# A change to a kernel

A Trainium2 kernel in Tile. Each change is traced through the code before it is run; then its result is given, and at the end why.

## The inputs

From the reference program:

~~~python
D_MODEL = 1024
BATCH = 1
SEQ = 256
DEPTH = 2
D_FF = 2816
GDN_HEADS = 8
GDN_DK = 128
GDN_DV = 128
CONV_K = 4
CHUNK = 64
MLA_HEADS = 8
Q_LORA = 384
KV_LORA = 256
QK_NOPE = 128
QK_ROPE = 64
V_HEAD = 128
ROPE_THETA = 10000.0
Q_BLOCK = 128
EPS = 1e-6
N_MOD = 9
GDN_QK = GDN_HEADS * GDN_DK
GDN_V = GDN_HEADS * GDN_DV
GDN_CONV_C = 2 * GDN_QK + GDN_V
MLA_QK = QK_NOPE + QK_ROPE
IN_SIZES = (GDN_CONV_C, GDN_V, GDN_HEADS, GDN_HEADS, Q_LORA, KV_LORA, QK_ROPE, D_MODEL, D_MODEL)
N_IN = GDN_CONV_C + GDN_V + 2 * GDN_HEADS + Q_LORA + KV_LORA + QK_ROPE + 2 * D_MODEL
GRID_W = 64
CTX_LEN = 256
N_MIXERS = 3
SSD_D_INNER = 2 * D_MODEL
SSD_HEAD_DIM = 64
SSD_N_HEADS = SSD_D_INNER // SSD_HEAD_DIM
SSD_N_GROUPS = 4
SSD_D_STATE = 128
SSD_CONV_W = 5
SSD_CHUNK = 128
SSD_GN = SSD_N_GROUPS * SSD_D_STATE
SSD_CONV_DIM = SSD_D_INNER + 2 * SSD_GN
SSD_IN_DIM = SSD_D_INNER + SSD_CONV_DIM + 2 * SSD_N_HEADS
POOL_WINDOWS = (2, 4, 8, 16)
POOL_GROUPS = 4
HY_ORDER = 2
def setup_inputs(seed=0):
    out = dict(first_inputs(seed))
    for name, value in second_inputs(seed + 1).items():
        if name != "x":
            out[name + "_2"] = value
    return out
def setup_inputs(seed=0):
    import zlib
    import numpy as np
    out = dict(_drawn_inputs(seed))
    spreads = {}
    factors = {'ada_b': 2.724,
     'mla_q_lat_gain': 8.0,
     'mla_kv_lat_gain': 4.514,
     'mla_q_norm': 8.0,
     'mla_k_norm': 8.0,
     'ctx_2': 3.927,
     'c_ctx_2': 3.368,
     'ssd_conv_b_2': 8.0,
     'ssd_d_2': 6.351,
     'ssd_norm_g_2': 13.66,
     'pool_b_2': 33.154,
     'pool_scale_2': 7.406}
    for name, (base, spread) in spreads.items():
        noise = np.random.default_rng([zlib.crc32(name.encode()), seed]).standard_normal(out[name].shape)
        drawn = base * np.exp(spread * noise) if base else spread * noise
        out[name] = __import__('jax').numpy.asarray(drawn.astype(out[name].dtype))
    for name, factor in factors.items():
        out[name] = (out[name] * factor).astype(out[name].dtype)
    return out
~~~

## The kernel

This version passes the check below. Parts that the changes do not touch are left out, as marked.

~~~python
import math
from contextlib import ExitStack
import numpy as np
import concourse.bass as bass
import concourse.tile as tile
from concourse import mybir
from concourse._compat import with_exitstack
F32 = mybir.dt.float32
R32 = mybir.dt.float32r
I32 = mybir.dt.int32
AF = mybir.ActivationFunctionType
ALU = mybir.AluOpType
AX = mybir.AxisListType
PSUM = bass.MemoryType.PSUM
P = 128
D = 1024
S = 256
NT = 2
FF = 2816
KD = D // P
EPS = 1e-6
CI = {}
# ... lines 23 to 40 left out
    def box(n, w):
        pos = np.arange(n)
        hi = np.minimum(pos + (w - w // 2), n)
        lo = np.maximum(pos - w // 2, 0)
        k = np.arange(n)[None]
        return ((k >= lo[:, None]) & (k < hi[:, None])).astype(np.float64), (hi - lo).astype(np.float64)
# ... lines 47 to 53 left out
CONSTS = const_array()
POOLQ = pool_array()
@with_exitstack
def block_kernel(ctx, tc, A, out, stop=None, skip=()):
    nc = tc.nc
    V, G, T = nc.vector, nc.gpsimd, nc.tensor
    ACT = nc.scalar
    cst = ctx.enter_context(tc.tile_pool(name="cst", bufs=1))
    rawp = ctx.enter_context(tc.tile_pool(name="rawp", bufs=4))
    hip = ctx.enter_context(tc.tile_pool(name="hip", bufs=5))
    lop = ctx.enter_context(tc.tile_pool(name="lop", bufs=5))
    hTp = ctx.enter_context(tc.tile_pool(name="hTp", bufs=1))
    pgp = ctx.enter_context(tc.tile_pool(name="pgp", bufs=41))
    adp = ctx.enter_context(tc.tile_pool(name="adp", bufs=2))
    acp = ctx.enter_context(tc.tile_pool(name="acp", bufs=1))
    gtp = ctx.enter_context(tc.tile_pool(name="gtp", bufs=2))
    smp = ctx.enter_context(tc.tile_pool(name="smp", bufs=2))
    psp = ctx.enter_context(tc.tile_pool(name="psp", bufs=4, space=PSUM))
    LAG, HELD, DEEP = 1, 3, 5
    names = [0]
    def nm(s):
        names[0] += 1
        return f"{s}_{names[0]}"
    def ps():
        return psp.tile([P, 512], F32, tag="ps", name=nm("ps"))
    def mmb():
        return psp.tile([P, 512], F32, tag="mm", name=nm("mm"))
    def pg(dt=F32):
        return pgp.tile([P, 512], dt, tag="pg", name=nm("pg"))
    def small(n, dt=F32, tag="sm", bufs=None):
        return smp.tile([P, n], dt, tag=f"{tag}{n}", name=nm(tag), **({"bufs": bufs} if bufs else {}))
    load = nc.sync.dma_start
    con = cst.tile([P, CONSTS.shape[1]], F32, name="con")
    load(con[:, 0:P], A["consts"][:, 0:P])
    def C(n):
        a, w = CI[n]
        return con[:, a:a + w]
    ident, ones = C("ident"), C("ones")
    xres = cst.tile([P, NT, D], F32, name="xres")
    def x(t, h):
        return xres[:, t, h * 512:(h + 1) * 512]
    def rows_load(srcs):
        st = pg()
        at = 0
        for a in srcs:
            load(st[at:at + a.shape[0], 0:P], a)
            at += a.shape[0]
        return st, at
    def rows_put(name, loaded):
        st, n = loaded
        t = cst.tile([P, n], F32, name=name)
        q = ps()
        T.transpose(q[:, 0:n], st[0:n, 0:P], ident[0:n, 0:n])
        V.tensor_copy(t, q[:, 0:n])
        return t
    def bcast_row(name, ap):
        t = cst.tile([P, ap.shape[-1]], F32, name=name)
        load(t, ap.partition_broadcast(P))
        return t
    def r128(ap):
        return ap.rearrange("(k p) -> k p", p=P)
    def rr(ap):
        return ap.rearrange("l (k p) -> (l k) p", p=P)
    first_key = (0, 0) if "first" not in skip else (1, 0)
    cond = cst.tile([P, 24], F32, name="cond")
# ... lines 119 to 121 left out
    gain, adab = {}, {}
    def vectors():
        if adab:
            return
        l_vecs = rows_load([r128(A["c"][0]), r128(A["c_2"][0]), r128(A["c_ctx_2"]), rr(A["norm_ffn1"]), rr(A["norm_mix"]),
                            rr(A["norm_ffn2"]), A["norm_g_2"].rearrange("l n (k p) -> (l n k) p", p=P)])
        l_first = l_adab(*first_key)
        vecs = rows_put("vecs", l_vecs)
        for b in (0, 1, 2):
            if b != first_key[0]:
                ACT.activation(cond[:, 8 * b:8 * b + 8], vecs[:, 8 * b:8 * b + 8], AF.Silu)
        gain.update({(0, l, s): vecs[:, 24 + 16 * s + 8 * l: 32 + 16 * s + 8 * l] for l in range(2) for s in range(3)})
        gain.update({(1, l, s): vecs[:, 72 + 24 * l + 8 * s: 80 + 24 * l + 8 * s] for l in range(2) for s in range(3)})
        adab[first_key] = rows_put("adab0", l_first)
    def h4(ap):
        return ap.rearrange("p (h d) -> p h d", d=P)
    def h8(ap):
        return ap.rearrange("p (h d) -> p h d", d=64)
    def bc(ap, d=P):
        return ap.unsqueeze(2).to_broadcast([P, ap.shape[1], d])
    def bcm(ap, n):
        return ap.unsqueeze(1).to_broadcast([P, n, ap.shape[1]])
    SL = [slice(h * P, (h + 1) * P) for h in range(4)]
# ... lines 145 to 147 left out
        V.tensor_scalar(out=v, in0=in_, scalar1=-0.5 * scale, scalar2=-0.5 * eps, op0=ALU.mult, op1=ALU.add)
        V.tensor_scalar(out=i, in0=v.bitcast(I32), scalar1=1, scalar2=None, op0=ALU.logical_shift_right)
        V.tensor_scalar(out=y.bitcast(I32), in0=i, scalar1=-1, scalar2=0x5F3759DF - 0x400000 + 0x40000000, op0=ALU.mult, op1=ALU.add)
# ... lines 151 to 157 left out
    def softplus(o, xin, n):
        e, z, z2, q = (small(n, tag=f"sp{i}", bufs=1) for i in range(4))
        V.scalar_tensor_tensor(out=e, in0=xin, scalar=-1.0, in1=xin, op0=ALU.mult, op1=ALU.min)
        ACT.activation(e, e, AF.Exp)
        V.tensor_scalar(out=z, in0=e, scalar1=2.0, scalar2=None, op0=ALU.add)
# ... lines 163 to 165 left out
        V.tensor_scalar(out=q, in0=z2, scalar1=2.0 / 17, scalar2=2.0 / 15, op0=ALU.mult, op1=ALU.add)
# ... lines 167 to 170 left out
        V.scalar_tensor_tensor(out=q, in0=q, scalar=2.0, in1=z, op0=ALU.add, op1=ALU.mult)
        V.scalar_tensor_tensor(out=o, in0=xin, scalar=0.0, in1=q, op0=ALU.max, op1=ALU.add)
    def T4(o, src):
        for sl in SL[0:src.shape[1] // P]:
            T.transpose(o[:, sl], src[:, sl], ident)
    def split(src):
        n = src.shape[1]
        hi, lo = pg(R32), pg(R32)
        ACT.copy(hi[:, 0:n], src)
        V.tensor_sub(lo[:, 0:n], src, hi[:, 0:n])
        return hi, lo
    def blocks_T(src):
        n = src.shape[1]
        q = ps()
        T4(q, src)
        hi, lo = split(q[:, 0:n])
        return [(hi[:, sl], lo[:, sl]) for sl in SL[0:n // P]]
# ... lines 188 to 190 left out
    def defer(n, fn):
        pending.append([n, fn])
    def flush():
        while pending:
            pending.pop(0)[1]()
    def tick():
        due = []
        for e in pending:
            e[0] -= 1
            if e[0] <= 0:
                due.append(e)
        for e in due:
            pending.remove(e)
            e[1]()
        if background and background[0][0] <= stage[0]:
            if next(background[0][1], StopIteration) is StopIteration:
                background.pop(0)
    def need(gen):
        while any(g_ is gen for _, g_ in background):
            if next(background[0][1], StopIteration) is StopIteration:
                background.pop(0)
    last = {}
    turn = [0]
    NOSYNC = mybir.DependencyInfo(mybir.DependencyClass.NoSync, mybir.DependencyReason.DATA)
    def in_order(kind, ins):
        ins = ins.ins
        if kind in last:
            tc.add_manual_dep(ins, last[kind].name, NOSYNC, reason="weights in order")
        last[kind] = ins
    def load_unit(w_ap, deep=False):
        n = w_ap.shape[0] // P
        cw = int(np.prod(w_ap.shape[1:]))
        raw = rawp.tile([P, 1024], F32, tag="raw", name=nm("raw"))
# ... lines 224 to 232 left out
        if deep:
            hi, lo = [pg(R32), pg(R32)], [pg(R32), pg(R32)]
            for j in range(2):
                r = raw[:, j * 512:(j + 1) * 512]
                in_order("hi", ACT.copy(hi[j], r))
                in_order(lane, eng.tensor_sub(lo[j], r, hi[j]))
            cut = lambda ap, a, b: ap[a // 512][:, a % 512:a % 512 + b - a]
        else:
            hi = hip.tile([P, 1024], R32, tag="hi", name=nm("hi"))
            lo = lop.tile([P, 1024], R32, tag="lo", name=nm("lo"))
            in_order("hi", ACT.copy(hi[:, 0:m], raw[:, 0:m]))
            in_order(lane, eng.tensor_sub(lo[:, 0:m], raw[:, 0:m], hi[:, 0:m]))
            cut = lambda ap, a, b: ap[:, a:b]
        return [tuple([cut(ap, i * cw + c, i * cw + min(cw, c + 512)) for c in range(0, cw, 512)] for ap in (hi, lo)) for i in range(n)]
    def mm3(o, sh, sl, mh, ml, first, last):
        T.matmul(o, sl, mh, start=first, stop=False)
        T.matmul(o, sh, mh, start=False, stop=False)
        T.matmul(o, sh, ml, start=False, stop=last)
    class Unit:
        def __init__(self, w_ap, mm, both=False, done=None):
            self.w, self.mm, self.both, self.done = w_ap, mm, both, done
            self.deep = self.held = False
            self.ws = None
    def tok_units(src, w_ap, dst, done=None):
# ... lines 257 to 259 left out
        out_ = []
        for k0 in range(0, kt, per):
            n = min(per, kt - k0)
            def mm(t, ws, k0=k0):
                d = dst(t)
                for i, (wh, wl) in enumerate(ws):
                    k = k0 + i
                    sh, sl = src(k, t)
                    for c0 in range(0, cw, 512):
                        c1 = min(cw, c0 + 512)
                        mm3(d[c0 // 512][:, 0:c1 - c0], sh, sl, wh[c0 // 512], wl[c0 // 512], k == 0, k == kt - 1)
            out_.append(Unit(w_ap[k0 * P:(k0 + n) * P], mm, done=done if k0 + n == kt else None))
        return out_
    def feat_units(hT, w_ap, done):
        acc = []
        def mm(k0, ws):
            hT.b(0)
            hT.b(1)
            if not acc:
                acc.extend(mmb() for _ in range(4))
            for m in range(4):
                for i, (wh, wl) in enumerate(ws):
                    k = k0 + i
                    mm3(acc[m][:, 0:S], wh[0][:, SL[m]], wl[0][:, SL[m]], hT.hi[:, k, :], hT.lo[:, k, :], k == 0, k == KD - 1)
                if k == KD - 1:
                    done(m, acc[m][:, 0:S])
        return [Unit(w_ap[k0 * P:(k0 + 2) * P], lambda t, ws, k0=k0: mm(k0, ws), both=True) for k0 in range(0, KD, 2)]
    pipe = []
    def second():
        u, ws = pipe.pop(0)
        u.mm(1, ws)
        if u.done:
            u.done(1)
    def seam(units, first):
        n = HELD + DEEP
        for i, u in enumerate(units[0:n] if first else units[-n:]):
            u.held = not u.both
            u.deep = i >= HELD and u.held and u.w.shape[1] in (512, 1024)
        return units
    def stream(units):
# ... lines 300 to 315 left out
    def drain(coming=()):
        todo = list(coming)
        while pipe:
            if todo:
                u = todo.pop(0)
                u.ws = load_unit(u.w, u.deep)
            second()
            tick()
    def advance(gen, n=4):
        for _ in range(n):
            if next(gen, StopIteration) is StopIteration:
                drain()
                return
    def run(*gens):
        for g_ in gens:
            for _ in g_:
                pass
    def first_of(gen, n):
        for _ in range(n):
            if next(gen, StopIteration) is StopIteration:
                return
            yield
    def both(*gens):
        gens = list(gens)
        while gens:
            for g_ in list(gens):
                if next(g_, StopIteration) is StopIteration:
                    gens.remove(g_)
                else:
                    yield
    def merge(core, fill, per):
        debt = 0.0
        for _ in core:
            debt += per
            while debt >= 1:
                debt -= 1
                if next(fill, StopIteration) is StopIteration:
                    debt = -1e9
    class Mods:
        def __init__(self, b, l, s, mul, add, conds=None, wide=False):
            self.b, self.l, self.s, self.mul, self.add = b, l, s, mul, add
            self.conds = conds or [8 * b]
            self.out = {}
            self.first = None
            self.wide = wide
            self.gen = {"sh": self.shift(), "sc": self.scale(), "gate": self.gates()}
        def sums(self, v, bias=False):
            w_l = A["ada_w" if self.b == 0 else "ada_w_2"][self.l]
            self.acc = []
            for i, _ in enumerate(self.conds):
                if i == 0:
                    a = acp.tile([P, D], F32, tag="acc", name=nm("acc"))
# ... lines 368 to 371 left out
            if bias:
                br = adp.tile([P, D], F32, tag="ad", name=nm("ad"))
                load(br[0:1, :], A["ada_b" if self.b == 0 else "ada_b_2"][self.l:self.l + 1, v * D:(v + 1) * D])
            for k in range(KD):
                a = adp.tile([P, D], F32, tag="ad", name=nm("ad"))
                load(a, w_l[k * P:(k + 1) * P, v * D:(v + 1) * D])
                for i, c0 in enumerate(self.conds):
                    sc = cond[:, c0 + k:c0 + k + 1]
                    todo = [(whole, a, slice(0, D))] if i == 0 else [(self.acc[i][h], a[:, sl], sl) for h in range(2) for sl in [slice(h * 512, (h + 1) * 512)]]
                    for o, w, sl in todo:
                        if k == 0:
                            ACT.activation(o, w, AF.Copy, scale=sc)
                            if bias:
                                V.tensor_add(o[0:1, :], o[0:1, :], br[0:1, sl])
                        else:
                            V.scalar_tensor_tensor(out=o, in0=w, scalar=sc, in1=o, op0=ALU.mult, op1=ALU.add)
                yield
            yield
            yield
        def cols(self, i, v, tag):
            o = small(KD, tag=tag, bufs=8)
            for h in range(2):
                q = ps()
                T4(q, self.acc[i][h])
                V.tensor_reduce(out=o[:, h * 4:h * 4 + 4], in_=h4(q), op=ALU.add, axis=AX.X)
            V.tensor_add(o, o, adab[self.b, self.l][:, v * KD:(v + 1) * KD])
            return o
        def rows(self, i, o, mul, add):
            for h in range(2):
                q = ps()
                T.matmul(q, ones, self.acc[i][h], start=True, stop=True)
                V.tensor_scalar(out=o[h], in0=q, scalar1=mul, scalar2=add, op0=ALU.mult, op1=ALU.add)
        def shift(self):
            v = 3 * self.s
            yield from self.sums(v, self.wide)
            if self.wide:
                o = [pg(), pg()]
                self.rows(0, o, 1.0, 0.0)
                self.out["sh"] = [o]
            else:
                self.out["sh"] = [self.cols(i, v, "msh") for i in range(len(self.conds))]
        def scale(self):
            v = 3 * self.s + 1
            yield from self.sums(v, self.wide)
            if self.wide:
                o = [pg(), pg()]
                self.rows(0, o, 1.0, 1.0)
                for h in range(2):
                    gr = pg()
                    load(gr, A["norm_g_2"][self.l, self.s, h * 512:(h + 1) * 512].partition_broadcast(P))
                    V.tensor_mul(o[h], o[h], gr)
                self.out["sc"] = [o]
            else:
                cs = [self.cols(i, v, "msc") for i in range(len(self.conds))]
                for c in cs:
                    V.scalar_tensor_tensor(out=c, in0=c, scalar=1.0, in1=gain[self.b, self.l, self.s], op0=ALU.add, op1=ALU.mult)
                self.out["sc"] = cs
        def gate_tile(self):
            return gtp.tile([P, D], F32, tag="gate", name=nm("gate"))
        def gates(self):
            yield from self.sums(3 * self.s + 2, True)
            got = []
            for i in range(len(self.conds)):
                o = self.gate_tile()
                self.rows(i, [o[:, h * 512:(h + 1) * 512] for h in range(2)], self.mul, self.add)
                if i == 0 and len(self.conds) > 1:
                    load(sc_["grow"], o[0:1, :])
                    o = None
                got.append(o)
            self.out["gate"] = got
        def early(self):
            self.part = {}
            w_l = A["ada_w" if self.b == 0 else "ada_w_2"][self.l]
            vs = (3 * self.s, 3 * self.s + 1)
            for i in range(4):
                sums = {v: ps() if i < 2 else pg()[:, 0:256] for v in vs}
                o2 = pg()[:, 0:256]
                for k0 in (0, 4):
                    for v in vs:
                        raw = rawp.tile([P, 1024], F32, tag="raw", name=nm("raw"))
                        c0 = v * D + i * 256
                        in_order("dma", load(raw.rearrange("p (k c) -> p k c", c=256), w_l[k0 * P:(k0 + 4) * P, c0:c0 + 256].rearrange("(k p) c -> p k c", p=P)))
                        for j in range(4):
                            k, o = k0 + j, sums[v]
                            sc, w = cond[:, self.conds[0] + k:self.conds[0] + k + 1], raw[:, j * 256:(j + 1) * 256]
                            if i < 2:
                                for n in range(2):
                                    T.matmul(o[:, 2 * k + n:2 * k + n + 1], w[:, SL[n]], sc, start=True, stop=True)
                            elif v == vs[0] and k % 2:
                                ACT.activation(w if k > 1 else o2, w, AF.Copy, scale=sc)
                                if k > 1:
                                    G.tensor_add(o2, o2, w)
                            elif k == 0:
                                V.tensor_scalar(out=o, in0=w, scalar1=sc, scalar2=None, op0=ALU.mult)
                            else:
                                V.scalar_tensor_tensor(out=o, in0=w, scalar=sc, in1=o, op0=ALU.mult, op1=ALU.add)
                if i == 0:
                    yield
                for n, v in zip(("sh", "sc"), vs):
                    c = small(2, tag=f"e{n}{i}", bufs=1)
                    if i < 2:
                        V.tensor_reduce(out=c, in_=sums[v][:, 0:16].rearrange("p (k n) -> p n k", n=2), op=ALU.add, axis=AX.X)
                    else:
                        if n == "sh":
                            V.tensor_add(sums[v], sums[v], o2)
                        q = ps()
                        T4(q, sums[v])
                        V.tensor_reduce(out=c, in_=q[:, 0:256].rearrange("p (h d) -> p h d", d=P), op=ALU.add, axis=AX.X)
                    V.tensor_add(c, c, adab[self.b, self.l][:, v * KD + i * 2:v * KD + i * 2 + 2])
                    if n == "sc":
                        V.scalar_tensor_tensor(out=c, in0=c, scalar=1.0, in1=gain[self.b, self.l, self.s][:, i * 2:i * 2 + 2], op0=ALU.add, op1=ALU.mult)
                    self.part[n, i] = c
                yield
        def cols_of(self, attr, i, h):
            return self.has(attr, i)[:, h * 4:h * 4 + 4]
        def part_of(self, attr, i):
            while (attr, i) not in self.part:
                next(self.first)
            return self.part[attr, i]
        def has(self, attr, i):
            if attr not in self.out:
                need(self.gen[attr])
                for _ in self.gen[attr]:
                    pass
            if self.out[attr][i] is None:
                o = self.gate_tile()
                load(o, sc_["grow"][0, :].partition_broadcast(P))
                self.out[attr][i] = o
            return self.out[attr][i]
    class Prep:
        def __init__(self, xs, m, i=0):
            self.xs, self.m, self.i = xs, m, i
            self.hi = None
            self.xn = {}
            self.made = set()
        def a(self, t):
            ss, r = small(2, tag="ss"), small(1, tag="rstd")
            xh = [self.xs(t, h) for h in range(2)]
            for h in range(2):
                xn = self.xn[t, h] = pg()
                ACT.activation(xn, xh[h], AF.Square, accum_out=ss[:, h:h + 1])
            V.tensor_add(ss[:, 0:1], ss[:, 0:1], ss[:, 1:2])
            rsqrt(r, ss[:, 0:1], 1.0 / D, EPS, 1)
            for h in range(2):
                V.tensor_scalar(out=self.xn[t, h], in0=xh[h], scalar1=r, scalar2=None, op0=ALU.mult)
        def feat(self, t, h):
            q = ps()
            T4(q, self.xn.pop((t, h)))
            f = pg()
            sh, sc = self.m.cols_of("sh", self.i, h), self.m.cols_of("sc", self.i, h)
            for k in range(4):
                j = k
                if j % 2:
                    ACT.activation(f[:, SL[j]], q[:, SL[j]], AF.Identity, scale=sc[:, k:k + 1], bias=sh[:, k:k + 1])
                else:
                    V.tensor_scalar(out=f[:, SL[j]], in0=q[:, SL[j]], scalar1=sc[:, k:k + 1], scalar2=sh[:, k:k + 1], op0=ALU.mult, op1=ALU.add)
            return f
        def room(self):
            if self.hi is None:
                self.hi = hTp.tile([P, KD, S], R32, tag="hTh", name=nm("hTh"))
                self.lo = hTp.tile([P, KD, S], R32, tag="hTl", name=nm("hTl"))
        def b(self, t, hs=(0, 1)):
            self.room()
            for h in hs:
                if (t, h) in self.made:
                    continue
                self.made.add((t, h))
                f = h4(self.feat(t, h))
                hv = self.hi[:, h * 4:h * 4 + 4, t * P:(t + 1) * P]
                ACT.copy(hv, f)
                V.tensor_sub(self.lo[:, h * 4:h * 4 + 4, t * P:(t + 1) * P], f, hv)
        def quarter(self, t, i):
            if (t, i) in self.made:
                return
            self.made.add((t, i))
            q, f = ps(), pg()
            T4(q, self.xn[t, i // 2][:, i % 2 * 256:i % 2 * 256 + 256])
            sh, sc = self.m.part_of("sh", i), self.m.part_of("sc", i)
            V.tensor_scalar(out=f[:, SL[0]], in0=q[:, SL[0]], scalar1=sc[:, 0:1], scalar2=sh[:, 0:1], op0=ALU.mult, op1=ALU.add)
            ACT.activation(f[:, SL[1]], q[:, SL[1]], AF.Identity, scale=sc[:, 1:2], bias=sh[:, 1:2])
            hv = self.hi[:, 2 * i:2 * i + 2, t * P:(t + 1) * P]
            fv = f[:, 0:256].rearrange("p (h d) -> p h d", d=P)
            ACT.copy(hv, fv)
            V.tensor_sub(self.lo[:, 2 * i:2 * i + 2, t * P:(t + 1) * P], fv, hv)
        def __call__(self, k, t):
            if self.m.first is not None:
                self.quarter(t, k // 2)
            else:
                self.b(t, (k // 4,))
            return self.hi[:, k, t * P:(t + 1) * P], self.lo[:, k, t * P:(t + 1) * P]
    def ending(acc, m, nxt):
        def done(t):
            gate = m.has("gate", 0)
            for h in range(2):
                tmp = pg()
                V.tensor_mul(tmp, acc[t][h], gate[:, h * 512:(h + 1) * 512])
                V.tensor_add(x(t, h), x(t, h), tmp)
            if nxt:
                nxt.a(t)
                defer(5 + t, lambda: nxt.b(t))
        return done
    def ahead(prep):
        for t in range(NT):
            prep.a(t)
            yield
        for _ in range(3):
            yield
        for t in range(NT):
            prep.b(t)
            yield
    class Lazy(dict):
        def __init__(self, n):
            self.n = n
        def __missing__(self, t):
            self[t] = [mmb() for _ in range(self.n)]
            return self[t]
    def ffn(hT, w1, w3, w2, ending_of, mid=(), seams=True, halves=None):
# ... lines 589 to 593 left out
            def done1(t, u1=u1, sg=sg, cw=cw):
                sg[t] = pg()
                ACT.activation(sg[t][:, 0:cw], u1[t][0][:, 0:cw], AF.Silu)
            def done3(t, u3=u3, sg=sg, cw=cw, c0=c0):
                V.tensor_mul(sg[t][:, 0:cw], sg[t][:, 0:cw], u3[t][0][:, 0:cw])
                def later():
                    for j, b in enumerate(blocks_T(sg[t][:, 0:cw])):
                        gT[c0 // P + j, t] = b
                defer(3, later)
            us += tok_units(hT, w1[:, c0:c0 + cw], u1.__getitem__, done1)
            us += tok_units(hT, w3[:, c0:c0 + cw], u3.__getitem__, done3)
        acc = Lazy(2)
        vs = tok_units(lambda k, t: gT[k, t], w2, acc.__getitem__, ending_of(acc))
        if halves:
            us = [us[j] for j in (0, 4, 1, 5, 2, 6, 3, 7)] + us[8:]
        if seams:
            if not halves:
                seam(us, True)
            seam(vs, False)
        yield us[0:HELD + DEEP]
        for i, _ in enumerate(stream(us)):
            if halves and i in (1, 3, 5):
                while pipe:
                    second()
# ... lines 618 to 620 left out
        mid = iter(mid)
        for i, _ in enumerate(stream(vs)):
            if i > LAG + 1:
                next(mid, None)
# ... lines 625 to 627 left out
    def more_biases():
        keys = [k_ for k_ in ((0, 0), (0, 1), (1, 0), (1, 1)) if k_ not in adab]
        ls = [l_adab(*k_) for k_ in keys]
        for _ in range(5):
            yield
        for k_, l_ in zip(keys, ls):
            adab[k_] = rows_put(f"adab{k_[0]}{k_[1]}", l_)
    def first_constants():
        ls = [rows_load([A["gdn_conv"][l].rearrange("j (k p) -> (j k) p", p=P), r128(A["mla_q_lat_gain"][l]),
# ... lines 637 to 643 left out
        V.tensor_scalar(out=nega, in0=nega, scalar1=-1.0, scalar2=None, op0=ALU.mult)
# ... lines 645 to 650 left out
        posi = cst.tile([P, NT], I32, name="posi")
        load(posi, A["positions"][0].rearrange("(t p) -> p t", p=P))
        posf = cst.tile([P, NT], F32, name="posf")
        V.tensor_copy(posf, posi)
        sin = cst.tile([P, NT, 32], F32, name="sin")
        cos = cst.tile([P, NT, 32], F32, name="cos")
        hpi = cst.tile([P, 1], F32, name="hpi")
# ... lines 658 to 660 left out
        for t in range(NT):
            ang, kk = small(32, tag="ang", bufs=1), small(32, tag="kk", bufs=1)
            V.tensor_scalar(out=ang, in0=C("freq"), scalar1=posf[:, t:t + 1], scalar2=None, op0=ALU.mult)
            V.tensor_scalar(out=kk, in0=ang, scalar1=1.0 / (2 * math.pi), scalar2=12582912.0, op0=ALU.mult, op1=ALU.add)
# ... lines 665 to 672 left out
    def rope(o, i, t, n):
        c, s = bcm(gmisc["cos"][:, t, :], n), bcm(gmisc["sin"][:, t, :], n)
        tmp = smp.tile([P, n, 32], F32, tag=f"rope{n}", name=nm("rope"), bufs=1)
        V.tensor_mul(o[:, :, 0:32], i[:, :, 0:32], c)
        V.tensor_mul(tmp, i[:, :, 32:64], s)
        V.tensor_sub(o[:, :, 0:32], o[:, :, 0:32], tmp)
        tmp = smp.tile([P, n, 32], F32, tag=f"rope{n}", name=nm("rope"), bufs=1)
        V.tensor_mul(o[:, :, 32:64], i[:, :, 32:64], c)
        V.tensor_mul(tmp, i[:, :, 0:32], s)
        V.tensor_add(o[:, :, 32:64], o[:, :, 32:64], tmp)
    at2 = lambda pages, h, t: pages[h // 2][:, (h % 2) * S + t * P:(h % 2) * S + (t + 1) * P]
    def token_mix(hT, l, ending_of, mid=()):
        mid = iter(mid)
        w = A["w_in"][l]
        gm = gmisc[l]
        conv = lambda j, ft: gm[:, j * 24 + ft:j * 24 + ft + 1]
        beta, g, gi, bgi, gl, lat = {}, {}, {}, {}, {}, {}
        sm = {}
        def small_units():
            us = []
            for i, (c0, cw) in reversed(list(enumerate(((4096, 512), (4608, 208))))):
                q = Lazy(1)
                def done(t, i=i, cw=cw, q=q):
                    sm[t, i] = pg() if i == 0 else small(208, tag="lat")
                    ACT.copy(sm[t, i][:, 0:cw], q[t][0][:, 0:cw])
                    if i == 0:
                        gates(t)
                us += tok_units(hT, w[:, c0:c0 + cw], q.__getitem__, done)
            return us
# ... lines 702 to 713 left out
            def later():
                q = ps()
                if t == 0:
                    T.matmul(q[:, 0:8], C("gt"), g[0], start=True, stop=True)
                    gl[0] = small(8, tag="gl")
                    ACT.activation(gl[0], q[:, 0:8], AF.Exp)
                else:
                    T.matmul(q[:, 8:16], C("le"), g[1], start=True, stop=True)
                    gi[1] = small(8, tag="gi")
                    ACT.activation(gi[1], q[:, 8:16], AF.Exp)
                    bgi[1] = small(8, tag="bgi")
                    V.tensor_mul(bgi[1], beta[1], gi[1])
            defer(5, later)
        def latents():
            for t in range(NT):
# ... lines 729 to 740 left out
                V.tensor_scalar(out=lk[:, 112:256], in0=kl1, scalar1=r2[:, 1:2], scalar2=None, op0=ALU.mult)
                kr, krr = small(64, tag=f"kr{t}", bufs=1), small(64, tag=f"krr{t}", bufs=1)
                V.tensor_mul(kr, kpe, gmisc["k_norm", l])
                ss2 = small(1, tag=f"kps{t}")
# ... lines 745 to 748 left out
                for src, n, base, nme in ((ln, 3, 96, "q"), (lk, 2, 99, "k")):
                    q = ps()
                    T4(q, src[:, 0:n * P])
                    full = pg()
                    for j in range(n):
# ... lines 754 to 756 left out
        def qkv_units(hg, out_):
            us = []
            for part in range(3):
                pages = out_[part] = []
                def done(m, acc, part=part, pages=pages):
                    if m % 2 == 0:
                        pages.append(pg())
# ... lines 764 to 778 left out
        def gdn(hg, qkv):
# ... lines 780 to 904 left out
            R = pg()
# ... lines 906 to 926 left out
        def onorm(t, src, rqt, hg_=None):
            o = pg()
            rqs = small(4, tag="rqs")
            V.tensor_scalar(out=rqs, in0=rqt, scalar1=P ** -0.5, scalar2=None, op0=ALU.mult)
            V.tensor_mul(h4(o), h4(src), bc(rqs))
            sq = pg()
            ACT.activation(sq, o, AF.Square)
            ss, rs = small(4, tag="oss"), small(4, tag="ors")
            V.tensor_reduce(out=ss, in_=h4(sq), op=ALU.add, axis=AX.X)
            rsqrt(rs, ss, 1.0 / P, EPS, 4)
            V.tensor_mul(h4(o), h4(o), bc(rs))
            og.setdefault(t, []).append(o)
        zs, aT = {}, {}
        def z_units():
            us = []
            for c in range(2):
                q = Lazy(1)
                def done(t, c=c, q=q):
                    zs[t, c] = pg()
                    ACT.activation(zs[t, c], q[t][0], AF.Silu)
                    G.tensor_mul(h4(zs[t, c]), h4(zs[t, c]), bcm(gmisc["ogain"][:, l * P:(l + 1) * P], 4))
                us += tok_units(hT, w[:, 3072 + c * 512:3072 + (c + 1) * 512], q.__getitem__, done)
            return us
        def gated(c):
            for t in range(NT):
                z = zs[t, c]
                V.tensor_mul(z, z, og[t][c])
                for j, b in enumerate(blocks_T(z)):
                    aT[c * 4 + j, t] = b
                yield
# ... lines 957 to 964 left out
                def done(t, nme=nme, q=q):
                    up[nme, t] = q[t][0]
                    if nme == "k":
                        k_part(i, t, up)
                    elif nme == "r":
                        up["r", t] = pg()
                        ACT.copy(up["r", t][:, 0:S], q[t][0][:, 0:S])
                    elif nme == "q":
                        q_part(i, t, up)
                    elif nme == "v":
                        up["vt", t] = pg()
                        ACT.copy(up["vt", t], q[t][0])
# ... lines 977 to 1020 left out
            def later():
                q = ps()
                T4(q, qn)
                up["qT", t] = pg()
                ACT.activation(up["qT", t], q, AF.Copy, scale=gm[:, 101:102])
                q = ps()
                T4(q, qo[:, 0:S])
                up["qrT", t] = pg()
                V.tensor_copy(up["qrT", t][:, 0:S], q[:, 0:S])
# ... lines 1030 to 1077 left out
        def branch_units(c, src, wb, then):
            q = Lazy(1)
            return tok_units(lambda k, t: src[k, t], wb[l][:, c * 512:(c + 1) * 512], q.__getitem__, lambda t: then(t, q[t][0]))
        def gate_units(c, c0, then):
            q = Lazy(1)
            return tok_units(hT, w[:, c0 + c * 512:c0 + (c + 1) * 512], q.__getitem__, lambda t: then(t, q[t][0]))
        def a_gate_units(c):
            def keep(t, q):
                ya[t, c] = pg()
                ACT.activation(ya[t, c], q, AF.Sigmoid)
            return gate_units(c, 4816, keep)
        def a_units():
            us = []
            for c in range(2):
                def mul(t, q, c=c):
                    V.tensor_mul(ya[t, c], ya[t, c], q)
                us += branch_units(c, aT, A["w_branch_a"], mul)
            return us
        def b_gate_units():
            us = []
            for c in range(2):
                def keep(t, q, c=c):
                    gb_[t, c] = pg()
                    ACT.activation(gb_[t, c], q, AF.Sigmoid)
                us += gate_units(c, 5840, keep)
            return us
        def b_units():
            us = []
            for c in range(2):
                def mul(t, q, c=c):
                    V.tensor_mul(gb_[t, c], gb_[t, c], q)
                    V.tensor_add(gb_[t, c], gb_[t, c], ya[t, c])
                    def later():
                        for j, b in enumerate(blocks_T(gb_[t, c])):
                            yT[c * 4 + j, t] = b
                    defer(3, later)
                us += branch_units(c, bT, A["w_branch_b"], mul)
            return us
# ... lines 1116 to 1150 left out
    HS = 32
    sc_ = {}
    dram = ctx.enter_context(tc.tile_pool(name="dram", bufs=1, space=bass.MemoryType.DRAM))
    if "second" not in skip:
        sc_["hctx"] = dram.tile([8, P, 512], F32, name="hctx")
        sc_["xctx"] = dram.tile([NT, 2, P, 512], F32, name="xctx")
        sc_["grow"] = dram.tile([1, D], F32, name="grow")
# ... lines 1158 to 1168 left out
        V.tensor_scalar(out=n, in0=n, scalar1=-1.0, scalar2=None, op0=ALU.mult)
# ... lines 1170 to 1190 left out
    def to_tok(pages, t):
        q = ps()
        for h in range(4):
            T.transpose(q[:, SL[h]], at2(pages, h, t), ident)
        return q
    class Dt:
        def __init__(self, hT):
            self.dt, self.dA, self.ex, self.dx = {}, {}, {}, {}
            q = Lazy(1)
            self.units = tok_units(hT, sw[:, 5120:5184], q.__getitem__, lambda t: self.make(t, q[t][0]))
# ... lines 1201 to 1217 left out
        def ended(self, xt, d, t, g):
            e = pg()
            G.tensor_mul(h8(e), h8(xt), bc(self.dx[t][:, d * HS + g * 8:d * HS + g * 8 + 8], 64))
            return e
        def decayed(self, h, d, t, g, st):
            o = pg()
            V.tensor_mul(h8(o), h8(h), bc(self.ex[t][:, 128 + d * HS + g * 8:128 + d * HS + g * 8 + 8], 64))
            V.tensor_add(o, o, st)
            return o
# ... lines 1227 to 1268 left out
    def ssd_lat(hT, ending_of):
# ... lines 1270 to 1273 left out
        def z_units(g):
            q = Lazy(1)
            def done(t):
                z[g, t] = pg()
                ACT.activation(z[g, t], q[t][0], AF.Silu)
            return tok_units(hT, sw[:, g * 512:(g + 1) * 512], q.__getitem__, done)
# ... lines 1280 to 1283 left out
        def shared():
            for t in range(NT):
                Bt[t] = pg()
                ACT.copy(Bt[t], to_tok(BT, t))
                q = ps()
                for g in range(4):
                    T.matmul(q[:, SL[g]], at2(BT, g, t), at2(CT, g, t), start=True, stop=True)
                for d in range(2):
                    cbm[d, t] = pg()
                    V.tensor_mul(h4(cbm[d, t]), h4(q), bcm(C("le" if d == 0 else "ge"), 4))
                yield
        y = {}
        def core(g):
# ... lines 1297 to 1299 left out
            def masked(t, i):
                for d in range(2):
                    h0 = d * HS + g * 8 + i * 4
                    gb[t, i, d] = pg()
                    G.tensor_mul(h4(gb[t, i, d]), bcm(C("le" if d == 0 else "ge"), 4), bc(dt.dA[t][:, h0:h0 + 4]))
# ... lines 1305 to 1324 left out
            for t in range(NT):
                xt[t] = pg()
                ACT.copy(xt[t], to_tok(xT[g], t))
                e[t] = pg()
                V.tensor_mul(h8(e[t]), h8(xt[t]), bc(dt.dx[t][:, hd(t)], 64))
# ... lines 1330 to 1341 left out
            for n, (t, i) in enumerate(steps):
# ... lines 1343 to 1345 left out
                E = pg()
# ... lines 1347 to 1371 left out
        def outs(g):
            for t in range(NT):
                q = ps()
                T4(q, y[g, t])
                hi, lo = pg(R32), pg(R32)
                for j, sl in enumerate(SL):
                    ng = sc_["misc"][:, 24 + g * 4 + j:24 + g * 4 + j + 1]
                    ACT.activation(hi[:, sl], q[:, sl], AF.Copy, scale=ng)
                    V.scalar_tensor_tensor(out=lo[:, sl], in0=q[:, sl], scalar=ng, in1=hi[:, sl], op0=ALU.mult, op1=ALU.subtract)
                    gT[g * 4 + j, t] = (hi[:, sl], lo[:, sl])
                yield
# ... lines 1383 to 1390 left out
        acc = Lazy(2)
        wo = stream(seam(tok_units(lambda k, t: gT[k, t], A["ssd_w_out_2"][0], acc.__getitem__, ending_of(acc)), False))
        run(outs(0), outs(1))
        advance(wo, 2)
# ... lines 1395 to 1398 left out
    class PoolPrep(Prep):
        def a(self, t):
            m = self.m
            if t == 0:
                self.q, self.rows = [], []
                for g in range(4):
                    self.q.append(pg())
                    load(self.q[g].rearrange("p (t l) -> p t l", t=NT), A["poolq"][g].rearrange("(t p) l -> p t l", p=P))
                for h in range(2):
                    pb, psc = pg(), pg()
                    load(pb, A["pool_b_2"][0].rearrange("g d -> (g d)")[h * 512:(h + 1) * 512].partition_broadcast(P))
                    load(psc, A["pool_scale_2"][0, h * 512:(h + 1) * 512].partition_broadcast(P))
                    G.tensor_mul(psc, psc, m.has("gate", 0)[:, h * 512:(h + 1) * 512])
                    G.tensor_mul(pb, pb, psc)
                    self.rows.append((pb, psc))
            Prep.a(self, t)
        def b(self, t):
            for h in range(2):
                u = self.xn.pop((t, h))
                V.tensor_mul(u, u, self.m.has("sc", 0)[h])
                V.tensor_add(u, u, self.m.has("sh", 0)[h])
                self.xn["u", t, h] = u
            for h in range(2):
                G.tensor_add(x(t, h), x(t, h), self.rows[h][0])
    def pool_mix(prep, m, nxt):
# ... lines 1424 to 1428 left out
        def ended(t):
            for h in range(2):
                tmp = pg()
                V.tensor_mul(tmp, acc[t][h], prep.rows[h][1])
                V.tensor_add(x(t, h), x(t, h), tmp)
            nxt.a(t)
            defer(4 - 2 * t, lambda: nxt.b(t))
        pooled = {}
        for g in range(4):
# ... lines 1438 to 1443 left out
            pooled[g] = split(q)
            us += tok_units(lambda k, t, g=g: tuple(a[:, k * S + t * P:k * S + (t + 1) * P] for a in pooled[g]), A["pool_w_2"][0, g],
                            lambda t, g=g: [acc[t][g // 2][:, (g % 2) * S:(g % 2 + 1) * S]], ended if g == 3 else None)
        run(stream(seam(us, False)))
    class Final:
        def a(self, t):
            ss, r = small(2, tag="ss"), small(1, tag="rstd")
            for h in range(2):
                sq = pg()
                ACT.activation(sq, x(t, h), AF.Square, accum_out=ss[:, h:h + 1])
            V.tensor_add(ss[:, 0:1], ss[:, 0:1], ss[:, 1:2])
            rsqrt(r, ss[:, 0:1], 1.0 / D, EPS, 1)
            for h in range(2):
                o, fg = pg(), pg()
                load(fg, A["final_g_2"][h * 512:(h + 1) * 512].partition_broadcast(P))
                V.scalar_tensor_tensor(out=o, in0=x(t, h), scalar=r, in1=fg, op0=ALU.mult, op1=ALU.mult)
                load(out[0, t * P:(t + 1) * P, h * 512:(h + 1) * 512], o)
        def b(self, t):
            pass
    class Stop(Final):
        def a(self, t):
            load(out[0, t * P:(t + 1) * P, :], xres[:, t, :])
    wffn = lambda l, n: (A["ffn_w_gate_2"][l, n], A["ffn_w_up_2"][l, n], A["ffn_w_down_2"][l, n])
    first, second_, third = ("first" not in skip), ("second" not in skip), ("third" not in skip)
    subs = []
# ... lines 1469 to 1485 left out
    def prep_of(i):
        if i == len(subs):
            return Final() if stop is None else Stop()
        return (PoolPrep if keys[i] == (1, 1, 1) else Prep)(x, mods[keys[i]])
# ... lines 1490 to 1492 left out
        def __init__(self, m, i):
            self.m, self.i = m, i
        def has(self, attr, _):
            return self.m.has(attr, self.i)
        def cols_of(self, attr, _, h):
            return self.m.cols_of(attr, self.i, h)
    def ctx_rows(src):
        def xs(t, h):
            q = pg()
            load(q, src(t, h))
            return q
        return xs
    raw_ctx = lambda t, h: A["ctx_2"][0, t * P:(t + 1) * P, h * 512:(h + 1) * 512]
    out_ctx = lambda t, h: sc_["xctx"][t, h]
    def ctx_ending(acc):
        def done(t):
            gate = cm[0].has("gate", 0)
            for h in range(2):
                xp = ctx_rows(raw_ctx)(t, h)
                tmp = pg()
                V.tensor_mul(tmp, acc[t][h], gate[:, h * 512:(h + 1) * 512])
                V.tensor_add(tmp, tmp, xp)
                load(out_ctx(t, h), tmp)
        return done
    def ctx_ffn(p0, mid, seams):
        g_ = ffn(p0, *wffn(0, 0), ctx_ending, mid, seams)
        next(g_)
        run(g_)
    work = []
    def plan(st, key, *attrs):
        if key in mods:
            for a_ in attrs:
                work.append((st, mods[key].gen[a_]))
# ... lines 1526 to 1528 left out
    def rest_of_constants():
        yield
        load(con[:, P:], A["consts"][:, P:])
        yield
    def load_x():
        for t in range(NT):
            load(xres[:, t, :], A["x"][0, t * P:(t + 1) * P, :])
    cur = prep_of(0)
    if keys[0][2] or not first:
        vectors()
    mixed = first and second_ and len(subs) > 2
    if not (mixed):
        load(con[:, P:], A["consts"][:, P:])
    if not first and second_:
        for g_ in (more_biases(), second_constants()):
            run(g_)
        run(ahead(p0))
        ctx_ffn(p0, (), False)
        drain()
        flush()
        run(ahead(p1))
        ssd_ctx(p1, ())
        drain()
        flush()
    elif not first:
        run(more_biases())
    fm = mods[keys[0]]
    halves = keys[0][2] == 0
    if halves:
        fm.first = fm.early()
    else:
        plan(0, keys[0], "sh", "sc")
    if mixed:
        work.append((0, rest_of_constants()))
    plan(0, keys[0], "gate")
    if first:
        work.append((0, more_biases()))
    if mixed:
        work.append((0, first_constants()))
        work.append((0, second_constants()))
        plan(0, (1, 0, 0), "sh", "sc")
        plan(0, keys[1], "sh", "sc")
        plan(1, (1, 0, 0), "gate")
        plan(1, (1, 0, 1), "sh", "sc")
        plan(1, keys[1], "gate")
        plan(1, keys[2], "sh", "sc")
        plan(2, keys[2], "gate")
        rest = range(3, len(keys))
    else:
        if first:
            run(first_constants())
        rest = range(1, len(keys))
    for i in rest:
        after_mixer = i > 1 and keys[i - 1][2] == 1
        if keys[i] not in ((1, 0, 0), (1, 0, 1)) or not mixed:
            plan(i - 1 - after_mixer, keys[i], "sh", "sc")
        if keys[i] == (1, 0, 1):
            work.append((i - 1, g2.gen["gate"]))
        elif keys[i] != (1, 0, 0) or not (mixed or not first):
            plan(i - (keys[i][2] == 1), keys[i], "gate")
    background.extend(work)
    load_x()
    if halves:
        next(fm.first)
        vectors()
        cur.room()
        for t in range(NT):
            cur.a(t)
        next(fm.first)
        for t in range(NT):
            cur.quarter(t, 0)
        next(fm.first)
    else:
        for t in range(NT):
            cur.a(t)
        for t in range(NT):
            cur.b(t)
    ready = None
    preps = [cur] + [prep_of(i + 1) for i in range(len(keys))]
    def make(i):
        key, cur, nxt = keys[i], preps[i], preps[i + 1]
        m = g2 if key == (1, 0, 1) else mods[key]
        woven = mixed and i < 2
        mid = ahead(p0 if i == 0 else p1) if woven else ()
        end = lambda acc: ending(acc, m, None if woven else nxt)
        if key == (1, 0, 1):
            return ssd_lat(cur, end)
        if key == (1, 1, 1):
            return pool_mix(cur, m, nxt)
        if key[0] == 0 and key[2] == 1:
            return token_mix(cur, key[1], end, mid)
        if key[0] == 0:
            w = [A[f"ffn{1 if key[2] == 0 else 2}_{n}"][key[1]] for n in ("w1", "w3", "w2")]
        else:
            w = wffn(key[1], key[2] // 2)
        return ffn(cur, *w, end, mid, halves=fm.first if i == 0 else None)
    gen = make(0)
    next(gen)
    for i in range(len(keys)):
        stage[0] = i
        run(gen)
        woven = mixed and i < 2
        coming = ()
        if i + 1 < len(keys):
            gen = make(i + 1)
            coming = next(gen)
        drain(() if woven else coming)
        if woven and i == 0:
            stage[0] = 1
            ctx_ffn(p0, ahead(preps[1]), False)
            drain()
        elif woven:
            stage[0] = 2
            ssd_ctx(p1, ahead(preps[2]))
            drain()
    flush()
_SKIP = ("hy_",)
def build(nc, shapes, stop=None, skip=()):
    A = {}
    for n, (shape, dt) in shapes.items():
        A[n] = nc.dram_tensor(n, shape, mybir.dt.from_np(np.dtype(dt)), kind="ExternalInput").ap()
    out = nc.dram_tensor("out_0_dram", (1, S, D), F32, kind="ExternalOutput").ap()
    with tile.TileContext(nc) as tc:
        block_kernel(tc, A, out, stop, skip)
def arrays_of(inputs):
    arrays = {n: np.ascontiguousarray(a) for n, a in inputs.items() if not n.startswith(_SKIP)}
    arrays["consts"] = CONSTS
    arrays["poolq"] = POOLQ
    return arrays
def kernel(**inputs):
    import concourse.bacc as _bacc
    from concourse.bass_utils import run_bass_kernel_spmd as _run
    nc = _bacc.Bacc("TRN2", target_bir_lowering=False, num_devices=1)
    arrays = arrays_of(inputs)
    build(nc, {n: (a.shape, a.dtype) for n, a in arrays.items()})
    r = _run(nc, [arrays], core_ids=[0])
    return r.results[0]["out_0_dram"]
~~~

## The check

Each version is built for the chip and then run in the instruction-level simulator with its race detector on. The run must end, and the outputs must be finite and agree with the reference within bounds. A version can fail by a data race, a semaphore race, a deadlock, NaN or inf, wrong values, a read of memory that it has not written, or a refusal by the build. The simulator fills memory that was never written with NaN and refuses most reads of bytes that still belong to an earlier tile. Tile gives a tile its slot at its first write; tiles of one tag take their slots in the order in which the code first writes them, while other ready work may be reordered; a deadlock over slots is found when the kernel is built.

## Change 1, to the kernel above

~~~diff
--- before.py
+++ after.py
@@ -443,21 +443,20 @@
             self.part = {}
             w_l = A["ada_w" if self.b == 0 else "ada_w_2"][self.l]
             vs = (3 * self.s, 3 * self.s + 1)
+            one = ident[0:1, 0:1]
             for i in range(4):
-                sums = {v: ps() if i < 2 else pg()[:, 0:256] for v in vs}
-                o2 = pg()[:, 0:256]
+                row, o, o2 = ps()[0:1, 0:256], pg()[:, 0:256], pg()[:, 0:256]
                 for k0 in (0, 4):
                     for v in vs:
                         raw = rawp.tile([P, 1024], F32, tag="raw", name=nm("raw"))
                         c0 = v * D + i * 256
                         in_order("dma", load(raw.rearrange("p (k c) -> p k c", c=256), w_l[k0 * P:(k0 + 4) * P, c0:c0 + 256].rearrange("(k p) c -> p k c", p=P)))
                         for j in range(4):
-                            k, o = k0 + j, sums[v]
+                            k = k0 + j
                             sc, w = cond[:, self.conds[0] + k:self.conds[0] + k + 1], raw[:, j * 256:(j + 1) * 256]
-                            if i < 2:
-                                for n in range(2):
-                                    T.matmul(o[:, 2 * k + n:2 * k + n + 1], w[:, SL[n]], sc, start=True, stop=True)
-                            elif v == vs[0] and k % 2:
+                            if v != vs[0]:
+                                T.matmul(row, sc, w, start=k == 0, stop=k == KD - 1)
+                            elif k % 2:
                                 ACT.activation(w if k > 1 else o2, w, AF.Copy, scale=sc)
                                 if k > 1:
                                     G.tensor_add(o2, o2, w)
@@ -467,20 +466,20 @@
                                 V.scalar_tensor_tensor(out=o, in0=w, scalar=sc, in1=o, op0=ALU.mult, op1=ALU.add)
                 if i == 0:
                     yield
-                for n, v in zip(("sh", "sc"), vs):
-                    c = small(2, tag=f"e{n}{i}", bufs=1)
-                    if i < 2:
-                        V.tensor_reduce(out=c, in_=sums[v][:, 0:16].rearrange("p (k n) -> p n k", n=2), op=ALU.add, axis=AX.X)
-                    else:
-                        if n == "sh":
-                            V.tensor_add(sums[v], sums[v], o2)
-                        q = ps()
-                        T4(q, sums[v])
-                        V.tensor_reduce(out=c, in_=q[:, 0:256].rearrange("p (h d) -> p h d", d=P), op=ALU.add, axis=AX.X)
-                    V.tensor_add(c, c, adab[self.b, self.l][:, v * KD + i * 2:v * KD + i * 2 + 2])
-                    if n == "sc":
-                        V.scalar_tensor_tensor(out=c, in0=c, scalar=1.0, in1=gain[self.b, self.l, self.s][:, i * 2:i * 2 + 2], op0=ALU.add, op1=ALU.mult)
-                    self.part[n, i] = c
+                b = lambda v: adab[self.b, self.l][:, v * KD + i * 2:v * KD + i * 2 + 2]
+                V.tensor_add(o, o, o2)
+                srow = pg()
+                ACT.copy(srow[0:1, 0:256], row)
+                q = ps()
+                T4(q, o)
+                for n in range(2):
+                    T.matmul(q[:, 256 + n:257 + n], srow[0:1, SL[n]], one, start=True, stop=True)
+                sh, sc = small(2, tag=f"esh{i}", bufs=1), small(2, tag=f"esc{i}", bufs=1)
+                V.tensor_reduce(out=sh, in_=q[:, 0:256].rearrange("p (h d) -> p h d", d=P), op=ALU.add, axis=AX.X)
+                V.tensor_add(sh, sh, b(vs[0]))
+                V.tensor_add(sc, q[:, 256:258], b(vs[1]))
+                V.scalar_tensor_tensor(out=sc, in0=sc, scalar=1.0, in1=gain[self.b, self.l, self.s][:, i * 2:i * 2 + 2], op0=ALU.add, op1=ALU.mult)
+                self.part["sh", i], self.part["sc", i] = sh, sc
                 yield
         def cols_of(self, attr, i, h):
             return self.has(attr, i)[:, h * 4:h * 4 + 4]
@@ -1589,11 +1588,11 @@
     background.extend(work)
     load_x()
     if halves:
+        for t in range(NT):
+            cur.a(t)
         next(fm.first)
         vectors()
         cur.room()
-        for t in range(NT):
-            cur.a(t)
         next(fm.first)
         for t in range(NT):
             cur.quarter(t, 0)
~~~

### Trace

1. The diff, hunk by hunk.
 - Hunk 1, in `early`: adds `one = ident[0:1, 0:1]`. The pair of per-`v` sums becomes one PSUM row (`ps()[0:1, 0:256]`, tag "ps") plus two 256-wide pages `o`, `o2` (tag "pg"). The scale vector (`v != vs[0]`) goes to the PE as an 8-step accumulation. The shift vector goes to V/ACT/G for all four `i`.
 - Hunk 2: the finish of each `i`. It adds `o2` to `o`, copies the row to a new page `srow`, transposes `o` into `q[:, 0:256]`, runs two K=1 matmuls into `q[:, 256:258]`, then does bias and gain into `esh{i}`, `esc{i}`.
 - Hunk 3: `cur.a(t)` for both `t` moves before the first `next(fm.first)` and before `vectors()`.

2. Branch chain of hunk 1, by hand for `v == vs[0]`. At k=0, `elif k % 2` is false and `k == 0` gives `V.tensor_scalar(out=o, ...)`, the first write of `o`. At k=1, `ACT.activation(w if k > 1 else o2, ...)` writes `o2`, its first write. At k=2, `scalar_tensor_tensor` adds into `o`. At k=3, ACT scales `w` in place and `G.tensor_add(o2, o2, w)` follows. At k=7 the pattern is that of k=3. So `o` has k = 0, 2, 4, 6 and `o2` has 1, 3, 5, 7, each 256 columns and fully written. `V.tensor_add(o, o, o2)` joins them. No term is dropped or doubled. GpSimd touches only SBUF here.

3. Is the name `o` still the right one? The old loop rebound `o = sums[v]`; the new one has `k = k0 + j` only, so `o` remains the page made at the top of the same `i`. `sc` is rebound by `sh, sc = small(2, ...)` at the end, but the next `i` sets `sc` again before use. The lambda `b` reads `i` and is called within the same trip. `self.b` is a different name.

4. The row accumulation. `T.matmul(row, sc, w, start=k == 0, stop=k == KD - 1)`: `sc` is [128, 1] stationary, `w` is [128, 256] moving, so the output is [1, 256], 1 KiB within one bank at partition 0. The order for `v == vs[1]` is k=0..3 from the first raw tile and k=4..7 from the second. k=0 starts, k=7 stops. All write the same bytes, so tracked dependencies keep the order, and the PE's matmuls complete in program order.
 The PSUM page of the Trainium skill says that a second starting matmul in the same bank and quadrant clears the bits of an open group. Could one land in this bank between k=0 and k=7? `row` is a slice of its own full-bank "ps" tile; every other matmul goes to another live tile and so another bank. The group is undisturbed.

5. Does the in-place ACT write of `w` spoil what the PE reads? `raw` is a fresh tile for each `(k0, v)`; the in-place write happens only on the `vs[0]` tile, the matmul reads only the `vs[1]` tile. Different slots while both live, and reuse is ordered by the tile's release.

6. Turning the row into columns. `ACT.copy(srow[0:1, 0:256], row)` writes partition 0, columns 0..255 of an otherwise unwritten page. The reads are `srow[0:1, SL[0]]` (0..127) and `srow[0:1, SL[1]]` (128..255). No unwritten byte is read. The matmul has lhsT [1, 128], rhs `one` [1, 1], output [128, 1]; contraction 1 on both sides, both starting at partition 0, all F32. It gives `q[p, 256+n] = srow[0, n*128+p] * ident[0,0]`. Column n, partition p is feature `i*256 + n*128 + p`, which matches the bias slice `v*KD + i*2 + n` and the gain slice `i*2:i*2+2`.

7. The content of `one`: `con[:, 0:P]` is loaded at the top and `ident` is used for 128-wide transposes before the rest of `con` arrives by `rest_of_constants`. `const_array` is left out; that `ident` is an identity inside the loaded columns follows from `rows_put`, which transposes with it in `vectors()` before that later load. Entry (0,0) of an identity is 1.

8. The shared bank of `q`. `T4(q, o)` transposes two blocks into columns 0..255, then the two matmuls with `start=True` hit columns 256 and 257 of the same bank. Does the start destroy the transposes? The PSUM page says it clears bits, not data, and nothing accumulates there afterwards. The reads are `q[:, 0:256]` and `q[:, 256:258]`, all written. The V readers each take one PSUM input (`V.tensor_add(sc, q[:, 256:258], b(vs[1]))`, with `b` in SBUF), within the limit of one. The dependency tracker orders PE writes and V reads of one bank.

9. Shift value: `tensor_reduce` of [128, 2, 128] over the last axis gives [128, 2] sums over the 128 partitions of `o`, per feature. That agrees with the old path for i ≥ 2, now applied to every `i`. Tags: `esh{i}`/`esc{i}` with `small(2)` equal the old `f"e{n}{i}"`, so no new slots.

10. First writers of `adab` and `gain`: `b(v)` and `gain[...]` are evaluated only after `if i == 0: yield`. The first `next` stops there, `vectors()` fills both, the second `next` resumes. Hunk 3 keeps that order: `next`, `vectors()`, `room()`, `next`.

11. Hunk 3: does `cur.a` need anything not there yet? It reads `xres` through `x(t, h)`; `load_x()` stands before it. It writes pages `xn`, small tiles `ss`, `rstd`, and calls `rsqrt`. Part of `rsqrt`'s body is left out; its printed lines use immediates only. `cur.a` reads neither `cond`, `vecs` nor `self.m`. `cur.room()` still precedes `quarter`, which reads `self.hi`.

12. Slots. "ps" has 4 and is taken in order of first write. At i=0: `row` is held across the yield while `vectors()` passes two "ps" tiles, each freed by its `V.tensor_copy`. The row is freed by `ACT.copy`, whose inputs are already in flight; then `q`. The old code held two there, so the pressure falls. "pg" has 41: four `xn` pages now come first and live until the quarters; the load pages (`st`) are transient, and each trip takes `o`, `o2`, `srow`, freed at its end. Nothing holding a slot waits for a later page. For their data, the raw tiles' consumers (ACT, V, G, PE) depend on `cond` and the loads only; the first writes of `row`, `o` and `o2` need a slot too.
 Is there a cycle from ACT being asked for the squares first? They wait for the x loads, issued earlier on the sync queue and dependent on nothing.

13. Numerics: the scale sum is now an fp32 matmul over K=128 with PSUM accumulation, then a product with 1.0. The old one was also an fp32 matmul with a later reduction. Only the rounding order differs. No bf16 or fp32r is involved.

14. Weighing. No fault followed from any place. The riskiest new access is the pair of starting matmuls in the bank that holds the transposes of `o`; `start=True, stop=True` on disjoint columns 256 and 257, with nothing accumulating afterwards, closes it. The remaining doubt is in the left-out bodies and in the build's handling of the 1-row shapes, which the printed lines support. The forecast is that the version passes.

Verdict before the run: it passes the check (chance of passing: 88 in 100).

### Result

The version passed the check.

## Why change 1 passed

A near version read memory that it had not written, or went out of bounds:

~~~text
RuntimeError: Attempt to read data for sbuf tensor con_88 (id: 6) accessed memory that's uninitialized
~~~

From that version to this one:

~~~diff
--- before.py
+++ after.py
@@ -444,5 +444,5 @@
             w_l = A["ada_w" if self.b == 0 else "ada_w_2"][self.l]
             vs = (3 * self.s, 3 * self.s + 1)
-            one = ones[0:1, 0:1]
+            one = ident[0:1, 0:1]
             for i in range(4):
                 row, o, o2 = ps()[0:1, 0:256], pg()[:, 0:256], pg()[:, 0:256]
~~~

The easiest place to break was the new operand `one`, the 1x1 moving operand of `T.matmul(q[:, 256 + n:257 + n], srow[0:1, SL[n]], one, start=True, stop=True)`. It must hold 1.0 when `early` finishes its first group, and at that time only part of `con` exists. The kernel begins with `load(con[:, 0:P], A["consts"][:, 0:P])`; the rest, `load(con[:, P:], A["consts"][:, P:])`, sits in `rest_of_constants`, which goes into `background` and is stepped by `tick` or `need`, after the `early` calls at the start.

`one = ident[0:1, 0:1]` lies in the loaded part: `rows_put` already transposes with `ident` inside `vectors()`, before that later load. Entry (0, 0) of an identity is 1.

The near version differs in one line, `one = ones[0:1, 0:1]`, and stopped with an uninitialized read of `con_88`. The table `CI` is left out, but the message and the sole differing line put `ones` in the columns not yet loaded; the message does not name the instruction, so the K=1 matmul is likely the reader. The value would have been 1 too; the time of the load decides.

The rule, that a read of bytes not yet written can be refused by the simulator, comes from the message; the load order comes from the code. In the passing kernel `rows` uses `ones` only in bodies reached later.

The trace in hindsight. Step 7 decided it: it asked who writes `one` before the read and closed it with the `con[:, 0:P]` load and the use of `ident` in `rows_put`. It leaned on left-out `const_array`, rightly flagged. Step 14 ranked the shared bank of `q` above this operand, although the near version failed at the operand.

Step 13 is false: "The old one was also an fp32 matmul with a later reduction" holds for `i < 2` only. For i = 2 and 3 the old scale sum was built by `V.tensor_scalar` and `V.scalar_tensor_tensor`, then `T4`. The conclusion, a change of rounding order, stands. Step 12's "Nothing holding a slot waits for a later page" is too strong: `row` keeps its "ps" slot until `ACT.copy` writes `srow`, a page taken after it; what avoids a deadlock is that a page is free then.

The pass settles the doubts over slots and 1-row shapes in the build and simulator; a chip run is not run.

To carry over. When a change to startup code takes a new slice of a constant tile that is loaded in parts, check which part is loaded before the first read, not only that the value is right.
